# A change to a kernel

A Trainium2 kernel in Tile. Each change is traced through the code before it is run; then its result is given, and at the end why.

## The inputs

From the reference program:

~~~python
D_MODEL = 1024
BATCH = 1
SEQ = 128
DEPTH = 1
DEC_BATCH = 1
DEC_SEQ = 1024
PAST_LEN = 128
GRID_W = 64
N_HEADS = 8
N_KV_HEADS = 2
HEAD_DIM = 128
GROUP = N_HEADS // N_KV_HEADS
ATTN_WIDTH = N_HEADS * HEAD_DIM
KV_WIDTH = N_KV_HEADS * HEAD_DIM
POOL_WINDOWS = (2, 4, 8, 16)
N_POOL_GROUPS = 4
POOL_GROUP_DIM = 128
POOL_WIDTH = N_POOL_GROUPS * POOL_GROUP_DIM
IN_WIDTH = ATTN_WIDTH + 2 * KV_WIDTH + POOL_WIDTH + 2 * D_MODEL
SPLITS = (ATTN_WIDTH, ATTN_WIDTH + KV_WIDTH, ATTN_WIDTH + 2 * KV_WIDTH,
          ATTN_WIDTH + 2 * KV_WIDTH + POOL_WIDTH, ATTN_WIDTH + 2 * KV_WIDTH + POOL_WIDTH + D_MODEL)
D_FF = 2816
N_MOD = 9
ROPE_THETA = 10000.0
Q_BLOCK = 128
LN_EPS = 1e-6
RMS_EPS = 1e-6
ALPHA = (2.0 * DEPTH) ** 0.25
BETA = (8.0 * DEPTH) ** -0.25
kernel_name = "hybrid_flow_prefix_gqa_pool_macaron"
_drawn_inputs = setup_inputs
def setup_inputs(seed: int = 0) -> dict:
    key = jax.random.key(seed)
    ks = jax.random.split(key, 24)
    f32 = jnp.float32
    def nrm(k, shape, scale):
        return jax.random.normal(k, shape, f32) * scale
    return {
        'x_prompt': nrm(ks[0], (BATCH, SEQ, D_MODEL), 1.0),
        'x_sample': nrm(ks[1], (DEC_BATCH, DEC_SEQ, D_MODEL), 1.0),
        'cache_k': nrm(ks[2], (DEC_BATCH, DEPTH, PAST_LEN, N_KV_HEADS, HEAD_DIM), 1.0),
        'cache_v': nrm(ks[3], (DEC_BATCH, DEPTH, PAST_LEN, N_KV_HEADS, HEAD_DIM), 1.0),
        'c': nrm(ks[4], (DEC_BATCH, D_MODEL), 1.0),
        'c_ctx': nrm(ks[5], (D_MODEL,), 1.0),
        'w_mod': nrm(ks[6], (DEPTH, D_MODEL, N_MOD * D_MODEL), 0.1 * D_MODEL ** -0.5),
        'b_mod': nrm(ks[7], (DEPTH, N_MOD * D_MODEL), 0.01),
        'ln_g': 1.0 + nrm(ks[8], (DEPTH, 3, D_MODEL), 0.02),
        'ln_b': nrm(ks[9], (DEPTH, 3, D_MODEL), 0.02),
        'ffn1_w1': nrm(ks[10], (DEPTH, D_MODEL, 2 * D_FF), D_MODEL ** -0.5),
        'ffn1_w2': nrm(ks[11], (DEPTH, D_FF, D_MODEL), BETA * D_FF ** -0.5),
        'w_in': nrm(ks[12], (DEPTH, D_MODEL, IN_WIDTH), D_MODEL ** -0.5),
        'q_norm_g': 1.0 + nrm(ks[13], (DEPTH, HEAD_DIM), 0.02),
        'k_norm_g': 1.0 + nrm(ks[14], (DEPTH, HEAD_DIM), 0.02),
        'pool_w': nrm(ks[15], (DEPTH, N_POOL_GROUPS, POOL_GROUP_DIM, POOL_GROUP_DIM), POOL_GROUP_DIM ** -0.5),
        'pool_scale': 1.0 + nrm(ks[16], (DEPTH, POOL_WIDTH), 0.1),
        'w_up_attn': nrm(ks[17], (DEPTH, ATTN_WIDTH, D_MODEL), ATTN_WIDTH ** -0.5),
        'w_up_pool': nrm(ks[18], (DEPTH, POOL_WIDTH, D_MODEL), POOL_WIDTH ** -0.5),
        'w_out': nrm(ks[19], (DEPTH, D_MODEL, D_MODEL), BETA * D_MODEL ** -0.5),
        'ffn2_w1': nrm(ks[20], (DEPTH, D_MODEL, 2 * D_FF), D_MODEL ** -0.5),
        'ffn2_w2': nrm(ks[21], (DEPTH, D_FF, D_MODEL), BETA * D_FF ** -0.5),
    }
def setup_inputs(seed=0):
    import zlib
    import numpy as np
    out = dict(_drawn_inputs(seed))
    spreads = {}
    factors = {'cache_k': 8.0,
     'cache_v': 8.0,
     'c': 3.271,
     'b_mod': 3.966,
     'ffn1_w1': 5.971,
     'ffn1_w2': 5.94,
     'q_norm_g': 8.0,
     'k_norm_g': 8.213,
     'pool_w': 3.765,
     'pool_scale': 8.0,
     'w_up_attn': 8.0,
     'w_up_pool': 3.737,
     'w_out': 3.679,
     'ffn2_w1': 5.874,
     'ffn2_w2': 5.878}
    for name, (base, spread) in spreads.items():
        noise = np.random.default_rng([zlib.crc32(name.encode()), seed]).standard_normal(out[name].shape)
        drawn = base * np.exp(spread * noise) if base else spread * noise
        out[name] = __import__('jax').numpy.asarray(drawn.astype(out[name].dtype))
    for name, factor in factors.items():
        out[name] = (out[name] * factor).astype(out[name].dtype)
    return out
~~~

## The kernel

This version passes the check below. Parts that the changes do not touch are left out, as marked.

~~~python
from collections import deque
from contextlib import ExitStack
from functools import partial
import concourse.bass as bass
import concourse.tile as tile
from concourse import mybir
from concourse._compat import with_exitstack
from concourse.masks import make_identity
F32 = mybir.dt.float32
F32R = mybir.dt.float32r
BF16 = mybir.dt.bfloat16
AF = mybir.ActivationFunctionType
ALU = mybir.AluOpType
AX = mybir.AxisListType
P = 128
D = 1024
KC = 8
NF = 22
G = 3
GT = 384
NT = 1152
HD = 128
ALPHA = 2.0 ** 0.25
EPS = 1e-6
SCALE = float(HD) ** -0.5
WINDOWS = (2, 4, 8, 16)
CTX0 = 8
LAT0 = 8 + 128 + 16
PW = LAT0 + 1024 + 8
LAT, CTX = 0, 1
LAG = 3
DVE_KC = (1, 4, 6)
LATE = 3
ORDER = "SSSTVTVTV"
class Layer:
    def __init__(self, tc, a, ctx):
        self.tc, self.nc, self.a = tc, tc.nc, a
        self.side = deque()
        self.n = 0
        ep = ctx.enter_context
        self.const = ep(tc.tile_pool(name="const", bufs=1))
        self.ph = self.xs = self.hs = None
        self.feed = ep(tc.tile_pool(name="feed", bufs=1))
        self.mods = iter(())
        self.ps = ep(tc.tile_pool(name="ps", bufs=8, space=bass.MemoryType.PSUM))
        self.dram = ep(tc.tile_pool(name="dram", bufs=1, space=bass.MemoryType.DRAM))
    def name(self, s):
        self.n += 1
        return f"{s}_{self.n}"
    def add_side(self, gen):
        self.side.append(gen)
    def tick(self, n=1):
        for _ in range(n):
            while self.side:
                try:
                    next(self.side[0])
                    break
                except StopIteration:
                    self.side.popleft()
            else:
                next(self.mods, None)
    def flush(self):
        while self.side:
            self.tick()
    def bank(self):
        return self.ps.tile([P, 512], F32, tag="w", name=self.name("w"))
    def xslot(self, shape=(P, 2, GT)):
        return self.xs.tile(list(shape), F32R, tag="x", name=self.name("x"), bufs=12)
    def qslot(self):
        return self.hs.tile([P, 2, GT], F32, tag="q", name=self.name("q"), bufs=12)
    def kvslot(self, dt=F32R, shape=(P, 2, GT)):
        return self.hs.tile(list(shape), dt, tag="kv", name=self.name("kv"), bufs=12)
    def t(self, shape, tag, dt=F32, bufs=2, pool=None):
        return (pool or self.ph).tile(list(shape), dt, tag=tag, name=self.name(tag), bufs=bufs)
    def split(self, hi, lo, src):
        self.nc.scalar.activation(hi, src, AF.Copy)
        self.nc.vector.tensor_tensor(lo, src, hi.bitcast(F32), ALU.subtract)
    def load(self, out, src):
        self.last_load = self.nc.sync.dma_start(out, src).ins
    def raw_tile(self):
        return self.feed.tile([P, D], F32, tag="raw", name=self.name("raw"), bufs=5)
    def raw(self, src, n=D):
        r = self.raw_tile()[:, :n]
        self.load(r if len(src.shape) == 2 else r.rearrange("p (a b) -> p a b", a=src.shape[1]), src)
        return r
    def weight(self, src, n=D):
        r = self.raw(src, n)
        hi, lo = self.opnd()[:, :n], self.opnd()[:, :n]
        self.split(hi, lo, r)
        return hi, lo
    def mm3(self, out, lhs, rhs, start, stop):
        (lh, ll), (rh, rl) = lhs, rhs
        mm = partial(self.nc.tensor.matmul, skip_group_check=True)
        mm(out, lhsT=lh, rhs=rh, start=start, stop=False)
        mm(out, lhsT=lh, rhs=rl, start=False, stop=False)
        mm(out, lhsT=ll, rhs=rh, start=False, stop=stop)
    def transpose(self, out, src):
        self.nc.tensor.transpose(out, src, self.ident)
    def rows(self, t):
        return slice(t * P, (t + 1) * P)
    def setup(self):
        nc, a, c = self.nc, self.a, self.const
        self.sil_t = c.tile([P, 2, KC], F32, tag="silt", name="silt")
        nc.gpsimd.dma_start(self.sil_t, a["c_t"])
        ones = c.tile([1, P], F32, tag="ones", name="ones")
        nc.vector.memset(ones, 1.0)
        self.sil = []
        for cond in range(2):
            s = c.tile([P, D], F32, tag=f"sil{cond}", name=f"sil{cond}")
            row = self.raw_tile()
            nc.sync.dma_start(row[:1], a["c_rows"][cond])
            for h in range(2):
                cs = slice(h * 512, (h + 1) * 512)
                b = self.bank()
                nc.tensor.matmul(b, lhsT=ones, rhs=row[:1, cs], start=True, stop=True)
                nc.scalar.activation(s[:, cs], b, AF.Silu)
            self.sil.append(s)
        nc.scalar.activation(self.sil_t, self.sil_t, AF.Silu)
        self.bmod = c.tile([P, 72], F32, tag="bmod", name="bmod")
        nc.gpsimd.dma_start(self.bmod, a["b_mod"])
        self.ident = c.tile([P, P], F32, tag="ident", name="ident")
        make_identity(nc, self.ident)
        self.mhalf = c.tile([P, 16], F32, tag="mhalf", name="mhalf")
        nc.gpsimd.memset(self.mhalf, -0.5)
        self.mod = c.tile([P, 2, 72], F32, tag="mod", name="mod")
        self.modulators = [c.tile([P, 2, 2, KC], F32, tag=f"md{i}", name=f"md{i}") for i in range(3)]
        dd = lambda s, n: self.dram.tile(list(s), F32, tag=n, name=n)
        self.gate_d = [[dd((KC, P), f"gate{i}_{cond}") for cond in range(2)] for i in range(3)]
        self.x1_d = [dd((P, 3, D), f"x1_{g}") for g in range(G)]
        self.x2_d = [dd((P, D), "x2_c"), dd((P, 4, D), "x2_0"), dd((P, 4, D), "x2_1")]
        self.h_d = [[dd((P, 8, 2, 512), f"h{i}_{g}") for g in range(6)] for i in range(2)]
        self.fc_d = [dd((P, D), f"fc{i}") for i in range(2)]
        self.sg_d = [[dd((P, 2 * GT), f"sg_{g}_{d}") for d in range(KC)] for g in range(G)]
    def junk(self):
        if "tmp" in self.pools:
            return self.pools["tmp"].tile([P, D], BF16, tag="tmp", name=self.name("junk"), bufs=6)
        return self.t([P, D], "junk", dt=BF16, bufs=1)
    def mod_block(self, b, src):
        nc = self.nc
        w = self.raw(src)
        for cond in range(2):
            junk = self.junk()
            nc.vector.scalar_tensor_tensor(
                junk, w, 1.0, self.sil[cond], ALU.mult, ALU.mult,
                accum_out=self.mod[:, cond, b : b + 1],
            )
            yield
    def shift_scale(self, i, kind, cond, ks, m):
        b = self.bmod[:, (3 * i + kind) * KC + ks.start : (3 * i + kind) * KC + ks.stop]
        o = self.modulators[i][:, kind, cond, ks]
        if kind == 0:
            self.nc.vector.tensor_tensor(o, m, b, ALU.add)
        else:
            self.nc.vector.scalar_tensor_tensor(o, m, 1.0, b, ALU.add, ALU.add)
    def mod_head(self, kc):
        nc, a = self.nc, self.a
        if kc in DVE_KC:
            for part in range(2):
                col = part * KC + kc
                w = self.raw(a["w_mod_v"][DVE_KC.index(kc), part])
                for cond in range(2):
                    junk = self.junk()
                    m = self.mod[:, cond, col : col + 1]
                    nc.vector.scalar_tensor_tensor(
                        junk, w, 1.0, self.sil[cond], ALU.mult, ALU.mult, accum_out=m
                    )
                    self.shift_scale(0, part, cond, slice(kc, kc + 1), m)
            return
        acc = self.bank()
        unit = a["w_mod_h"][kc - sum(k < kc for k in DVE_KC)]
        for lo in range(0, KC, 4):
            w = self.raw(unit[:, lo : lo + 4].rearrange("p k c -> p (k c)")).rearrange("p (k c) -> p k c", k=4)
            for k in range(4):
                nc.tensor.matmul(
                    acc[:2, :256], lhsT=self.sil_t[:, :, lo + k], rhs=w[:, k, :],
                    start=lo + k == 0, stop=lo + k == KC - 1,
                )
        rows = self.pc()[:2, :256]
        nc.scalar.activation(rows, acc[:2, :256], AF.Copy)
        b = self.bank()
        for part in range(2):
            nc.tensor.transpose(b[:, 2 * part : 2 * part + 2], rows[:, part * P : (part + 1) * P], self.ident[:2, :2])
        for part in range(2):
            for cond in range(2):
                self.shift_scale(0, part, cond, slice(kc, kc + 1), b[:, 2 * part + cond : 2 * part + cond + 1])
    def mod_part(self, part):
        for b in range(part * KC, (part + 1) * KC):
            yield from self.mod_block(b, self.a["w_mod"][b - 2 * KC])
        nc, c = self.nc, self.const
        i, kind = divmod(part, 3)
        cols = slice(part * KC, (part + 1) * KC)
        for cond in range(2):
            m, b = self.mod[:, cond, cols], self.bmod[:, cols]
            if kind < 2:
                self.shift_scale(i, kind, cond, slice(0, KC), m)
            else:
                gt = c.tile([P, KC], F32, tag="gt", name=self.name("gt"), bufs=2)
                nc.vector.tensor_tensor(gt, m, b, ALU.add)
                if i != 1:
                    nc.vector.tensor_scalar(gt, gt, 0.5, None, ALU.mult)
                nc.gpsimd.dma_start(
                    self.gate_d[i][cond].rearrange("k p -> p k"), gt,
                    allow_slow_non_contiguous=True,
                )
        yield
    def modulate(self, slot, src, i, kc, g):
        m = self.raw_tile()[:, :GT]
        if g == 0:
            self.modulated(m[:, :P], src[:, :P], i, CTX, kc)
            self.modulated(m[:, P:], src[:, P:], i, LAT, kc)
        else:
            self.modulated(m, src, i, LAT, kc)
        self.split(slot[:, 0, :], slot[:, 1, :], m)
    def x_from_dram(self, src, i, g, out):
        for q in range(4):
            r = self.raw(src[g][:, :, q * 256 : (q + 1) * 256], 768)
            for k in range(2):
                b = self.bank()
                for t in range(3):
                    self.transpose(b[:, t * P : (t + 1) * P], r[:, t * 256 + k * P : t * 256 + (k + 1) * P])
                s = self.xslot()
                self.modulate(s, b[:, :GT], i, 2 * q + k, g)
                out.append(s)
                yield
    def norm_consts(self, i, pool):
        nc, a = self.nc, self.a
        lg = self.t([P, D], "lg", bufs=1, pool=pool)
        lb = self.t([P, D], "lb", bufs=1, pool=pool)
        with self.tc.issue_after(self.last_load):
            nc.sync.dma_start(lg, a["ln_g"][i].partition_broadcast(P))
            nc.sync.dma_start(lb, a["ln_b"][i].partition_broadcast(P))
        return lg, lb
    def norm_gates(self, i, pool):
        out = []
        for cond in range(2):
            t = self.t([P, D], f"gate{cond}", bufs=1, pool=pool)
            flat = self.gate_d[i][cond].rearrange("k p -> (k p)")
            self.nc.sync.dma_start(t, flat.partition_broadcast(P))
            out.append(t)
        return out
    def residual_norm(self, g, acc, *args):
        for j in range(3):
            yield from self.norm_tile(3 * g + j, (acc[0][j], acc[1][j]), *args)
    def norm_tile(self, t, acc, gates, aff, res_of, dst):
# ... lines 245 to 254 left out
        for h, cs in enumerate(halves):
            nc.vector.tensor_tensor(y[:, cs], acc[h], gate[:, cs], ALU.mult)
        yield
        nc.vector.scalar_tensor_tensor(y, res, ALPHA, y, ALU.mult, ALU.add, accum_out=mu)
        nc.vector.tensor_scalar(mu, mu, -1.0 / D, None, ALU.mult)
        nc.scalar.activation(res, y, AF.Square, bias=mu, accum_out=rs)
        nc.gpsimd.tensor_scalar(rs, rs, 1.0 / D, EPS, ALU.mult, ALU.add)
        nc.gpsimd.tensor_tensor(rs, rs, self.mhalf[:, 0:1], ALU.pow)
        yield
        nc.vector.scalar_tensor_tensor(y, y, mu, lg, ALU.add, ALU.mult)
        yield
        nc.vector.scalar_tensor_tensor(y, y, rs, lb, ALU.mult, ALU.add)
        nc.gpsimd.dma_start(dst(t), y)
        yield
    def open_pools(self, stack, name, tags):
        tile_pool = lambda t: self.tc.tile_pool(name=f"{name}_{t}", bufs=1, reuse_waits="tile")
        self.pools = {t: stack.enter_context(tile_pool(t)) for t in tags}
        self.ph = None
    def opnd(self):
        return self.pools["op"].tile([P, 1024], F32R, tag="op", name=self.name("op"), bufs=self.op_bufs)
    def tsum(self):
        return self.pools["ts"].tile([P, 2, 512], F32, tag="ts", name=self.name("ts"), bufs=2)
    def tmp(self):
        return self.pools["tmp"].tile([P, 512], F32, tag="tmp", name=self.name("tmp"), bufs=6)
    def pc(self, dt=F32):
        return self.pools["pc"].tile([P, 512], dt, tag="pc", name=self.name("pc"), bufs=12)
    def parted(self, src, tag, bufs):
        t = self.pools[tag].tile([P, 2, 512], F32R, tag=tag, name=self.name(tag), bufs=bufs)
        self.split(t[:, 0, :], t[:, 1, :], src)
        return t[:, 0, :], t[:, 1, :]
    def wide(self, src, n=1024):
        if n == 512:
            o = self.opnd()
            hi, lo = o[:, :512], o[:, 512:]
        else:
            hi, lo = self.opnd(), self.opnd()
        self.split(hi, lo, src)
        return hi, lo
    def flat(self, t):
        return t.rearrange("p a b -> p (a b)")
    def modulated(self, out, src, i, cond, kc):
        md = self.modulators[i]
        self.nc.scalar.activation(
            out, src, AF.Identity, bias=md[:, 0, cond, kc : kc + 1], scale=md[:, 1, cond, kc : kc + 1]
        )
    def piece_input(self, n, kc):
        m = self.pc()
        self.nc.sync.dma_start(m, self.a["x_l"][n, kc])
        self.modulated(m, m, 0, LAT, kc)
        return m
    def piece_dram(self, n, kc):
        r = self.raw(self.x2_d[1 + n][:, :, kc * P : (kc + 1) * P], 512)
        b = self.bank()
        for t in range(4):
            self.transpose(b[:, t * P : (t + 1) * P], r[:, t * P : (t + 1) * P])
        m = self.pc()
        self.modulated(m, b, 2, LAT, kc)
        return m
    def first_operand(self, piece, kc):
        self.A["A11" if kc < 4 else "A12"].append(self.parted(piece(0, kc), "ax", 8))
    def sum_operands(self, piece, k):
        tt = self.nc.vector.tensor_tensor
        s, r = piece(1, k), piece(1, k + 4)
        tt(s, s, r, ALU.add)
        self.A["S1"].append(self.parted(s, "b1", 8))
        tt(s, s, piece(0, k), ALU.subtract)
        self.A["S2"].append(self.parted(s, "b1", 8))
        return s, r, piece(0, k + 4)
    def last_operands(self, s, r, x):
        tt = self.nc.vector.tensor_tensor
        tt(x, x, s, ALU.subtract)
        self.A["S4"].append(self.parted(x, "b2", 12))
        tt(s, r, s, ALU.subtract)
        self.A["S3"].append(self.parted(s, "b2", 12))
        self.A["A22"].append(self.parted(r, "b2", 12))
    def ctx_x(self, x, i, kcs):
        for kc in kcs:
            m = self.pc()[:, :P]
            self.modulated(m, x[kc], i, CTX, kc)
            ks = slice(kc % 4 * P, (kc % 4 + 1) * P)
            self.split(self.xc[kc // 4][0][:, ks], self.xc[kc // 4][1][:, ks], m)
    def ctx_up(self, b, w, kc, n):
        hi, lo = self.wide(self.raw(w, 2 * n), 2 * n)
        ks = slice(kc % 4 * P, (kc % 4 + 1) * P)
        xh, xl = self.xc[kc // 4]
        for s in range(2):
            ns = slice(s * n, (s + 1) * n)
            self.mm3(b[s][:, :n], (xh[:, ks], xl[:, ks]), (hi[:, ns], lo[:, ns]), kc == 0, kc == KC - 1)
            yield
    def ctx_ffn(self, i, x, w1c, w1t, w2):
        nc = self.nc
        self.xc = [(self.pc(F32R), self.pc(F32R)) for _ in range(2)]
        x()
        yield
        acc = None
        for c in range(6):
            n = 256 if c == 5 else 512
            banks = [self.bank(), self.bank()]
            for kc in range(KC):
                yield from self.ctx_up(banks, w1t[kc] if c == 5 else w1c[c, kc], kc, n)
            h = self.pc()
            nc.scalar.activation(h[:, :n], banks[0][:, :n], AF.Silu)
            nc.vector.tensor_tensor(h[:, :n], h[:, :n], banks[1][:, :n], ALU.mult)
            if acc is None:
                acc = [self.bank(), self.bank()]
            b = self.bank()
            for j in range(n // P):
                self.transpose(b[:, j * P : (j + 1) * P], h[:, j * P : (j + 1) * P])
            hh, hl = self.pc(F32R), self.pc(F32R)
            self.split(hh[:, :n], hl[:, :n], b[:, :n])
            yield
            for j in range(n // P):
                f = 4 * c + j
                js = slice(j * P, (j + 1) * P)
                hi, lo = self.wide(self.raw(w2[f]))
                for d in range(2):
                    ds = slice(d * 512, (d + 1) * 512)
                    self.mm3(acc[d], (hh[:, js], hl[:, js]), (hi[:, ds], lo[:, ds]), f == 0, f == NF - 1)
                    yield
        for d in range(2):
            o = self.pc()
            nc.scalar.activation(o, acc[d], AF.Copy)
            nc.gpsimd.dma_start(self.fc_d[i][:, d * 512 : (d + 1) * 512], o)
            yield
    def up_unit(self, b, name, w, k, start, stop):
        ks = slice(k * P, (k + 1) * P)
        self.mm3(b, (w[0][:, ks], w[1][:, ks]), self.A[name][k], start, stop)
    def up_prod(self, b, name, w, start, ticks=1):
        for k in range(4):
            self.up_unit(b, name, w, k, start and k == 0, k == 3)
        self.tick(ticks)
        next(self.mods, None)
    def keep_h(self, m, n, h, h_d):
        f, kh = m % 11, m // 11
        self.nc.gpsimd.dma_start(h_d[f // 2][:, 2 * kh + n, f % 2, :], h)
    def h_sums(self, m, h1, h2, h_d):
        if m < 11:
            return
        nc = self.nc
        tt = nc.vector.tensor_tensor
        g, j = divmod(m - 11, 2)
        r = self.raw(h_d[g][:, 0:2, j, :])
        s2, s1 = r[:, :512], r[:, 512:]
        tt(s1, s1, h2, ALU.add)
        tt(s2, s1, s2, ALU.subtract)
        nc.gpsimd.dma_start(h_d[g][:, 4:6, j, :], r.rearrange("p (a b) -> p a b", a=2))
        for w, h in ((6, h1), (7, h2)):
            s = self.pc()
            tt(s, h, s2, ALU.subtract)
            nc.gpsimd.dma_start(h_d[g][:, w, j, :], s)
    def up_pair(self, m, w1, h_d):
        nc = self.nc
        add, sub = (partial(nc.vector.tensor_tensor, op=o) for o in (ALU.add, ALU.subtract))
        halves = lambda t: (t[:, :512], t[:, 512:])
        ra, rb = self.raw(w1[2 * m]), self.raw(w1[2 * m + 1])
        (b11, b21), (b12, b22) = halves(ra), halves(rb)
        hi, lo = self.wide(ra)
        Y = self.bank()
        self.up_prod(Y, "A11", (hi[:, :512], lo[:, :512]), True)
        s1 = self.tmp()
        nc.scalar.activation(s1, Y, AF.Copy)
# ... lines 416 to 418 left out
        sub(t[:, 1, :], b22, t[:, 0, :])
        t12 = self.wide(self.flat(t))
        Z = self.bank()
        self.up_prod(Z, "A12", (hi[:, 512:], lo[:, 512:]), True, 2)
        add(s1, Z, s1)
        nc.scalar.activation(s1, s1, AF.Silu)
        yield
        w22 = self.wide(b22, 512)
        X = self.bank()
        self.up_prod(X, "S1", [halves(w)[0] for w in t12], True)
        s5 = self.tmp()
        nc.scalar.activation(s5, X, AF.Copy)
        yield
        sub(b11, t[:, 1, :], b11)
        sub(b21, b21, t[:, 1, :])
        t34 = self.wide(ra)
        self.up_prod(Y, "S2", [halves(w)[1] for w in t12], False, 2)
        u2 = self.tmp()
        nc.scalar.activation(u2, Y, AF.Copy)
# ... lines 438 to 445 left out
        yield
        self.up_prod(Y, "A22", [halves(w)[1] for w in t34], False)
        sa = self.tmp()
        nc.scalar.activation(sa, Y, AF.Silu)
        nc.vector.tensor_tensor(s5, s5, sa, ALU.mult)
        self.keep_h(m, 1, s5, h_d)
        self.h_sums(m, u2, s5, h_d)
        yield
    def lead(self, w1, h_d, piece, make):
        nc = self.nc
        add, sub = (partial(nc.vector.tensor_tensor, op=o) for o in (ALU.add, ALU.subtract))
        copy = lambda out, b: nc.scalar.activation(out, b, AF.Copy)
        R = range(4)
        half = lambda ab, p, row: w1[2 * p + ab][:, row * 512 : (row + 1) * 512]
        part = lambda ab, p, row: self.raw(half(ab, p, row), 512)
        def prod(b, name, w, start):
            for k in range(4):
                self.up_unit(b, name, w, k, start and k == 0, k == 3)
        W = [self.wide(part(0, p, 0), 512) for p in R]
        Y = [self.bank() for p in R]
        for kc in range(4):
            make(kc)
            self.first_operand(piece, kc)
            for p in R:
                self.up_unit(Y[p], "A11", W[p], kc, kc == 0, kc == 3)
        s1 = [self.tmp() for p in R]
        for p in R:
            copy(s1[p], Y[p])
        W = [self.wide(part(0, p, 1), 512) for p in R]
        Z = [self.bank() for p in range(2)]
        S = []
        for k in range(4):
            make(4 + k)
            self.first_operand(piece, 4 + k)
            for p in range(2):
                self.up_unit(Z[p], "A12", W[p], k, k == 0, k == 3)
            S.append(self.sum_operands(piece, k))
        for p in R:
            if p >= 2:
                Z.append(self.bank())
                prod(Z[p], "A12", W[p], True)
            add(s1[p], Z[p], s1[p])
            nc.scalar.activation(s1[p], s1[p], AF.Silu)
        ts = [self.tsum() for _ in range(2)]
        T = [ts[p // 2][:, p % 2, :] for p in R]
        X, s5 = [], []
        for p in R:
            r = self.raw_tile()
            for ab in range(2):
                self.load(r[:, ab * 512 : (ab + 1) * 512], half(ab, p, 0))
            sub(T[p], r[:, 512:], r[:, :512])
            X.append(self.bank())
            prod(X[p], "S1", self.wide(T[p], 512), True)
        for p in R:
            r = part(1, p, 1)
            sub(T[p], r, T[p])
            prod(Y[p], "S2", self.wide(T[p], 512), False)
            self.last_operands(*S[p])
        for p in R:
            s5.append(self.pc())
            copy(s5[p], X[p])
            u2 = self.tmp()
            copy(u2, Y[p])
            prod(X[p], "S4", self.wide(part(1, p, 1), 512), False)
            add(u2, X[p], u2)
            nc.vector.tensor_tensor(u2, u2, s1[p], ALU.mult)
            self.keep_h(p, 0, u2, h_d)
        for p in R:
            r = part(0, p, 0)
            sub(r, T[p], r)
            prod(Y[p], "S3", self.wide(r, 512), False)
            add(s5[p], Y[p], s5[p])
            r = part(0, p, 1)
            sub(r, r, T[p])
            prod(Y[p], "A22", self.wide(r, 512), False)
            sa = self.tmp()
            nc.scalar.activation(sa, Y[p], AF.Silu)
            nc.vector.tensor_tensor(s5[p], s5[p], sa, ALU.mult)
            self.keep_h(p, 1, s5[p], h_d)
    def up(self, w1, h_d):
        cur = self.up_pair(4, w1, h_d)
        next(cur), next(cur)
        for m in range(4, NF):
            nxt = self.up_pair(m + 1, w1, h_d) if m + 1 < NF else iter(())
            for _ in range(3):
                next(cur)
            next(nxt, None)
            next(cur)
            next(nxt, None)
            next(cur)
            cur = nxt
    def down(self, i, w2, h_d, norms, order, half, last):
        nc = self.nc
        add, sub = (partial(nc.vector.tensor_tensor, op=o) for o in (ALU.add, ALU.subtract))
        groups = [(f, min(2, 11 - f)) for f in range(0, 11, 2)]
        ops = lambda: self.pools["so"].tile([P, 1024], F32R, tag="so", name=self.name("so"), bufs=14 if last else 6)
        where = {"M1": 0, "M2": 2, "M4": 3, "M6": 4, "M5": 5, "M3": 6, "M7": 7}
        chain = [None] * len(groups)
        def left(name, g):
            c = groups[g][1]
            r = self.raw(h_d[g][:, where[name], :c, :], c * 512)
            hi, lo = ops()[:, : c * 512], ops()[:, : c * 512]
            self.split(hi, lo, r)
            return hi, lo
        def weights(f, c, kh, cols):
            r = self.raw_tile()
            for j in range(c):
                self.load(r[:, j * 512 : (j + 1) * 512], w2[11 * kh + f + j][:, cols * 512 : (cols + 1) * 512])
            return r[:, : c * 512]
        def right(name, g):
# ... lines 556 to 572 left out
            return hi, lo
        def unit(acc, S, T, c, j, first, end):
            js = lambda k: slice(k * 512 + j * P, k * 512 + (j + 1) * P)
            for k in range(c):
                ks = slice(k * 512, (k + 1) * 512)
                self.mm3(acc[j], (S[0][:, js(k)], S[1][:, js(k)]), (T[0][:, ks], T[1][:, ks]), first and k == 0, end and k == c - 1)
        def product(name, acc, start, done, tail=2, ticks=1):
            kept = []
            for g, (f, c) in enumerate(groups):
                S, T = left(name, g), right(name, g)
# ... lines 583 to 595 left out
        X = [self.bank() for _ in range(4)]
        Y = [self.bank() for _ in range(4)]
# ... lines 598 to 604 left out
        def done2(j):
            copy(y2[j][:, 0, :], Y[j])
            self.add_side(norm(half[1] + j, y2[j]))
        product("M4", Y, False, done2)
        product("M3", X, False, lambda j: add(y1[j][:, 1, :], X[j], y1[j][:, 1, :]), ticks=3)
        Z = [self.bank() for _ in range(4)]
        def done1(j):
            add(y1[j][:, 0, :], Z[j], y1[j][:, 0, :])
            g = norm(half[0] + j, y1[j], fine=last and j == 3)
            if last:
                for _ in g:
                    pass
            else:
                self.add_side(g)
# ... lines 619 to 622 left out
    def ctx_sum(self, i):
        y = self.t([P, 2, 512], "yc", bufs=1)
        with self.tc.issue_after(self.last_load):
            self.nc.sync.dma_start(self.flat(y), self.fc_d[i])
        return y
    def norms(self, i, res_of, dst):
        nc, a = self.nc, self.a
        lg, lb, gl, gc = (self.t([P, D], "nc", bufs=4) for _ in range(4))
        with self.tc.issue_after(self.last_load):
            nc.sync.dma_start(lg, a["ln_g"][i].partition_broadcast(P))
            nc.sync.dma_start(lb, a["ln_b"][i].partition_broadcast(P))
            for cond, t in ((CTX, gc), (LAT, gl)):
                nc.sync.dma_start(t, self.gate_d[i][cond].rearrange("k p -> (k p)").partition_broadcast(P))
        def norm(t, y, fine=False):
            y = self.flat(y)
            gate = gc if t == 0 else gl
            res = self.t([P, D], "res", bufs=2)
            with self.tc.issue_after(self.last_load):
                nc.sync.dma_start(res, res_of(t))
            rs = self.t([P, 1], "rs")
            mu = self.t([P, 1], "mu")
            nc.vector.tensor_tensor(y, y, gate, ALU.mult)
            yield
            nc.vector.scalar_tensor_tensor(y, res, ALPHA, y, ALU.mult, ALU.add, accum_out=mu)
            nc.vector.tensor_scalar(mu, mu, -1.0 / D, None, ALU.mult)
            nc.scalar.activation(res, y, AF.Square, bias=mu, accum_out=rs)
            nc.gpsimd.tensor_scalar(rs, rs, 1.0 / D, EPS, ALU.mult, ALU.add)
            nc.gpsimd.tensor_tensor(rs, rs, self.mhalf[:, 0:1], ALU.pow)
            yield
            for cs in [slice(0, 512), slice(512, D)] if fine else [slice(0, D)]:
                nc.vector.scalar_tensor_tensor(y[:, cs], y[:, cs], mu, lg[:, cs], ALU.add, ALU.mult)
                nc.vector.scalar_tensor_tensor(y[:, cs], y[:, cs], rs, lb[:, cs], ALU.mult, ALU.add)
                (nc.sync if last_stage(i) else nc.gpsimd).dma_start(dst(t)[:, cs], y[:, cs])
            yield
        return norm
    def ffn(self, i, head, res_of, dst, order, half, beside=None):
        a, tc = self.a, self.tc
        s = str(1 + i // 2)
        h_d = self.h_d[i // 2]
        self.op_bufs = 8
        tags = ("op", "pc", "ax", "tmp", "b1", "ts", "b2") if i == 0 else ("op", "tmp", "pc", "b1", "ts", "b2", "ax")
        with ExitStack() as st:
            self.open_pools(st, "up" + s, tags)
            self.A = {n: [] for n in ("A11", "A12", "A22", "S1", "S2", "S3", "S4")}
            piece, make, ctx_x, mods = head()
            self.lead(a["w1_" + s], h_d, piece, make)
            self.mods = mods
            self.add_side(self.ctx_ffn(i // 2, ctx_x, a["w1c_" + s], a["w1t_" + s], a["w2_" + s]))
            self.up(a["w1_" + s], h_d)
            self.flush()
            for _ in self.mods:
                pass
        if beside:
            beside()
        with ExitStack() as st:
            self.open_pools(st, "down" + s, ("op", "tc", "so", "y", "rest") if i == 0 else ("op", "tc", "y", "rest", "so"))
            self.ph = self.pools["rest"]
            self.down(i // 2, a["w2_" + s], h_d, lambda: self.norms(i, res_of, dst), order, half, last_stage(i))
    def head_input(self):
        nc, a = self.nc, self.a
        def ctx_x():
            for q in range(4):
                x = self.pc()
                nc.sync.dma_start(x[:, :256], a["x_c"][q])
                self.ctx_x({q: x[:, :P], q + 4: x[:, P:256]}, 0, (q, q + 4))
        def mods():
            for part in range(2, 5):
                yield from self.mod_part(part)
        return self.piece_input, self.mod_head, ctx_x, mods()
    def head_dram(self):
        def ctx_x():
            r = self.raw(self.x2_d[0])
            for k in range(0, KC, 4):
                b = self.bank()
                for j in range(4):
                    self.transpose(b[:, j * P : (j + 1) * P], r[:, (k + j) * P : (k + j + 1) * P])
                self.ctx_x({k + j: b[:, j * P : (j + 1) * P] for j in range(4)}, 2, range(k, k + 4))
        return self.piece_dram, lambda kc: None, ctx_x, self.mod_part(8)
    def x2_of(self, t):
        return self.x2_d[0] if t == 0 else self.x2_d[1 + (t - 1) // 4][:, (t - 1) % 4]
    def down_unit(self, acc, w, lhs, j, first, last):
        js = slice(j * P, (j + 1) * P)
        for part, wi, f, l in ((0, 0, first, False), (0, 1, False, False), (1, 0, False, last)):
            for h in range(2):
                self.nc.tensor.matmul(
                    acc[h][j], lhsT=lhs[:, part, js], rhs=w[wi][:, h * 512 : (h + 1) * 512], start=f, stop=l
                )
    def group_down(self, units, lhs):
        acc = [[self.bank() for _ in range(3)] for _ in range(2)]
        n = units.shape[0]
        for kc in range(n):
            w = self.weight(units[kc])
            self.tick()
            for j in range(3):
                self.down_unit(acc, w, lhs[kc], j, kc == 0, kc == n - 1)
        return acc
    def mixer_in(self, first, pool):
        nc, a, tc = self.nc, self.a, self.tc
        self.kT = [(self.kvslot(), self.kvslot()) for _ in range(G)]
        self.v = [(self.kvslot(shape=(P, 3, 256)), self.kvslot(shape=(P, 3, 256))) for _ in range(G)]
        self.kc_T = pool.tile([P, 2, P], F32, tag="kcT", name="kcT")
        self.vc = [pool.tile([P, 256], F32R, tag=f"vc{i}", name=f"vc{i}") for i in range(2)]
        with tc.tile_pool(name="pq", bufs=2, reuse_waits="tile") as pq:
            self.ph = pq
            qg = pq.tile([P, 2, HD], F32, tag="qg", name="qg", bufs=1)
            nc.sync.dma_start(qg[:, 0, :], a["q_norm_g"].partition_broadcast(P))
            nc.sync.dma_start(qg[:, 1, :], a["k_norm_g"].partition_broadcast(P))
            for i in range(4):
                nc.gpsimd.memset(self.pin[i][:, :CTX0], 0.0)
                nc.gpsimd.memset(self.pin[i][:, CTX0 + P : LAT0], 0.0)
                nc.gpsimd.memset(self.pin[i][:, PW - 8 :], 0.0)
            ck = pq.tile([P, 2, P], F32, tag="kvs", name="ck")
            nc.sync.dma_start(ck, a["cache_k"])
            self.split(self.kT[0][0][:, :, :P], self.kT[0][1][:, :, :P], ck)
            cv = pq.tile([P, 256], F32, tag="kvs", name="cv")
# ... lines 738 to 747 left out
    def rope_table(self, t, w, qg, pq):
        nc = self.nc
        cs = self.t([P, 2, 64], "cs", pool=pq)
        nc.sync.dma_start(cs, self.a["rope"][:, t])
        tb = self.t([P, 4, 64], "tb", pool=pq)
        for k, (trig, half) in enumerate(((0, 0), (1, 1), (1, 0), (0, 1))):
            nc.gpsimd.tensor_tensor(tb[:, k, :], cs[:, trig, :], qg[:, w, half * 64 : half * 64 + 64], ALU.mult)
        return tb
    def rms_scale(self, ss, n, scale):
        nc = self.nc
        r = self.t([P, 8], "rr")
        nc.gpsimd.tensor_scalar(r[:, :n], ss, 1.0 / HD, EPS, ALU.mult, ALU.add)
        nc.gpsimd.tensor_tensor(r[:, :n], r[:, :n], self.mhalf[:, :n], ALU.pow)
        if scale != 1.0:
            nc.gpsimd.tensor_scalar(r[:, :n], r[:, :n], scale, None, ALU.mult)
        return r[:, :n]
    def rope(self, x, o, tb, nh, pq):
        nc = self.nc
        bc = lambda k: tb[:, k, :].unsqueeze(1).broadcast_to([P, nh, 64])
        x1, x2 = x[:, :, :64], x[:, :, 64:]
        for dst, y1, y2, k, op in ((o[:, :, :64], x1, x2, 0, ALU.subtract), (o[:, :, 64:], x1, x2, 2, ALU.add)):
            tt = self.t([P, 8, 64], "rt", pool=pq, bufs=1)[:, :nh, :]
            nc.vector.tensor_tensor(dst, y1, bc(k), ALU.mult)
            nc.vector.tensor_tensor(tt, y2, bc(k + 1), ALU.mult)
            nc.vector.tensor_tensor(dst, dst, tt, op)
# ... lines 773 to 833 left out
    def feature_block(self, w, xT):
        wh, wl = self.weight(w)
        acc = self.bank()
        for kc in range(KC):
            if kc == 2:
                self.tick()
            ks = slice(kc * P, (kc + 1) * P)
            x = xT[kc]
            self.mm3(acc[:, :GT], (wh[:, ks], wl[:, ks]), (x[:, 0, :], x[:, 1, :]), kc == 0, kc == KC - 1)
        return acc
    def project(self, g, xT, qg, pq, nxt):
        nc, a = self.nc, self.a
        def pin(i):
            acc = self.feature_block(a["w_pin"][i], xT)
            dst = self.pin[i]
            if g == 0:
                nc.scalar.activation(dst[:, CTX0 : CTX0 + P], acc[:, :P], AF.Copy)
                nc.scalar.activation(dst[:, LAT0 : LAT0 + 256], acc[:, P:GT], AF.Copy)
            else:
                o = LAT0 + g * GT - P
                nc.scalar.activation(dst[:, o : o + GT], acc[:, :GT], AF.Copy)
        for i in range(4 if g + 1 < G else 4 - LATE):
            pin(i)
        def keyvals():
            kv = [self.bank() for _ in range(3)]
            for u in range(4):
                wh, wl = self.weight(a["w_kv"][u])
                self.tick()
                for k2 in range(2):
                    kc = 2 * u + k2
                    ws = slice(k2 * 512, (k2 + 1) * 512)
                    for j in range(3):
                        js = slice(j * P, (j + 1) * P)
                        self.mm3(kv[j], (xT[kc][:, 0, js], xT[kc][:, 1, js]), (wh[:, ws], wl[:, ws]), kc == 0, kc == KC - 1)
            self.add_side(self.keys(g, kv, qg, pq))
        def gate(d):
            sg = self.t([P, 2, GT], "sg")
            for s in range(2):
                acc = self.feature_block(a["w_gate"][2 * d + s], xT)
                nc.scalar.activation(sg[:, s, :], acc[:, :GT], AF.Sigmoid)
            nc.gpsimd.dma_start(self.sg_d[g][d], sg.rearrange("p a b -> p (a b)"))
# ... lines 875 to 892 left out
            def late():
                for i in range(4 - LATE, 4):
                    pin(i)
                    yield
            self.late = late()
    def pooling(self, pool):
        nc, a = self.nc, self.a
        pwh, pwl = self.weight(a["pool_w"], 4 * P)
        psc = pool.tile([P, 4], F32, tag="psc", name="psc")
        nc.sync.dma_start(psc, a["pool_scale"])
        edge = pool.tile([P, 4, 16], F32, tag="edge", name="edge")
# ... lines 904 to 983 left out
    def scores(self, t, hp, s, qh, ql):
# ... lines 985 to 987 left out
        S = []
# ... lines 989 to 1007 left out
    def probs(self, s, pr, pT):
        for c in range(G):
            b = self.bank()
            for j in range(3):
                self.transpose(b[:, j * P : (j + 1) * P], pr[:, c, j * P : (j + 1) * P])
            ph, pl = pT[c]
            self.split(ph[:, :, s, :], pl[:, :, s, :], b[:, :GT].rearrange("p (j t) -> p j t", j=3))
            yield
# ... lines 1016 to 1033 left out
    def attention(self, pool):
# ... lines 1035 to 1038 left out
        def start(k):
            if k >= len(pairs):
                return
            t, hp = pairs[k]
            g, j = divmod(t, 3)
            qh = self.t([P, 2, P], "qh", dt=F32R, pool=self.mix)
            ql = self.t([P, 2, P], "ql", dt=F32R, pool=self.mix)
            self.split(qh, ql, self.q[g][hp][:, :, j * P : (j + 1) * P])
            st[k] = [qh, ql, None]
# ... lines 1048 to 1051 left out
        V = nothing
        for n in range(n2 + LAG + 2):
# ... lines 1054 to 1056 left out
            S = T = nothing
            if n < n2:
                S = self.scores(*pairs[k], s, st[k][0], st[k][1])
            m = n - LAG
            if 0 <= m < n2:
# ... lines 1062 to 1064 left out
                T = self.probs(sm, pr.pop(m), st[km][2])
            m = n - LAG - 2
            if m >= 0 and m % 2 == 0:
                V = self.values(*pairs[m // 2], st.pop(m // 2)[2])
# ... lines 1069 to 1085 left out
        for kc in range(KC):
# ... lines 1087 to 1108 left out
    def run(self):
# ... lines 1110 to 1112 left out
        with ExitStack() as right:
            def beside():
                self.xs = right.enter_context(tc.tile_pool(name="xs", bufs=1, side="right", reuse_waits="tile"))
# ... lines 1116 to 1124 left out
    def mixer(self, x):
        tc = self.tc
        with tc.tile_pool(name="pin", bufs=1, reuse_waits="tile") as pool, tc.tile_pool(
            name="hs", bufs=1, reuse_waits="tile"
        ) as self.hs:
            self.pin = [pool.tile([P, PW], F32, tag=f"pin{i}", name=f"pin{i}") for i in range(4)]
            self.q = [[self.qslot() for _ in range(4)] for _ in range(G)]
            with tc.tile_pool(name="mix", bufs=1, reuse_waits="tile") as mix:
                self.mix = mix
                def mods():
                    for part in (5, 6, 7):
                        yield from self.mod_part(part)
                self.mods = mods()
                self.mixer_in(x, mix)
                with tc.tile_pool(name="at", bufs=1, reuse_waits="tile") as ap:
                    self.ph = ap
                    self.attention(ap)
            with tc.tile_pool(name="uo", bufs=1, reuse_waits="tile") as ap:
# ... lines 1143 to 1153 left out
def last_stage(i):
    return i == 2
@with_exitstack
def layer_kernel(ctx: ExitStack, tc: tile.TileContext, a):
    Layer(tc, a, ctx).run()
_OUTS = {"y": (NT, D), "new_k": (P, 256), "new_v": (P, 256)}
def _layout(inputs):
# ... lines 1161 to 1163 left out
    def cols(w, nb):
        k = w.shape[0] // P
        return con(w.reshape(k, P, nb, P).transpose(2, 1, 0, 3)).reshape(nb, P, k * P)
    def paired(w):
        b = cols(w, w.shape[1] // P)
        n = b.shape[0] // 2
        return con(b.reshape(2, n, P, -1).transpose(1, 0, 2, 3)).reshape(2 * n, P, -1)
    def chunks(w, at, n, width):
        b = w.reshape(KC, P, 2, -1)[..., at : at + n * width].reshape(KC, P, 2, n, width)
        return con(b.transpose(3, 0, 1, 2, 4)).reshape(n, KC, P, 2 * width)
    x = np.concatenate([f["x_prompt"][0], f["x_sample"][0]], axis=0)
    w_in = f["w_in"][0]
    wm = f["w_mod"][0]
# ... lines 1177 to 1230 left out
def kernel(**inputs):
# ... lines 1232 to 1235 left out
    a = {k: nc.dram_tensor(k, v.shape, F32, kind="ExternalInput").ap() for k, v in arrays.items()}
    for k, shape in _OUTS.items():
        a[k] = nc.dram_tensor(k, shape, F32, kind="ExternalOutput").ap()
# ... lines 1239 to 1249 left out
~~~

## The check

Each version is built for the chip and then run in the instruction-level simulator with its race detector on. The run must end, and the outputs must be finite and agree with the reference within bounds. A version can fail by a data race, a semaphore race, a deadlock, NaN or inf, wrong values, a read of memory that it has not written, or a refusal by the build. The simulator fills memory that was never written with NaN and refuses most reads of bytes that still belong to an earlier tile. Tile gives a tile its slot at its first write; tiles of one tag take their slots in the order in which the code first writes them, while other ready work may be reordered; a deadlock over slots is found when the kernel is built.

## Change 1, to the kernel above

~~~diff
--- before.py
+++ after.py
@@ -101,20 +101,10 @@
     def setup(self):
         nc, a, c = self.nc, self.a, self.const
         self.sil_t = c.tile([P, 2, KC], F32, tag="silt", name="silt")
-        nc.gpsimd.dma_start(self.sil_t, a["c_t"])
-        ones = c.tile([1, P], F32, tag="ones", name="ones")
-        nc.vector.memset(ones, 1.0)
-        self.sil = []
-        for cond in range(2):
-            s = c.tile([P, D], F32, tag=f"sil{cond}", name=f"sil{cond}")
-            row = self.raw_tile()
-            nc.sync.dma_start(row[:1], a["c_rows"][cond])
-            for h in range(2):
-                cs = slice(h * 512, (h + 1) * 512)
-                b = self.bank()
-                nc.tensor.matmul(b, lhsT=ones, rhs=row[:1, cs], start=True, stop=True)
-                nc.scalar.activation(s[:, cs], b, AF.Silu)
-            self.sil.append(s)
+        nc.sync.dma_start(self.sil_t, a["c_t"])
+        self.ones = c.tile([1, P], F32, tag="ones", name="ones")
+        nc.vector.memset(self.ones, 1.0)
+        self.sil = [c.tile([P, D], F32, tag=f"sil{cond}", name=f"sil{cond}") for cond in range(2)]
         nc.scalar.activation(self.sil_t, self.sil_t, AF.Silu)
         self.bmod = c.tile([P, 72], F32, tag="bmod", name="bmod")
         nc.gpsimd.dma_start(self.bmod, a["b_mod"])
@@ -131,6 +121,17 @@
         self.h_d = [[dd((P, 8, 2, 512), f"h{i}_{g}") for g in range(6)] for i in range(2)]
         self.fc_d = [dd((P, D), f"fc{i}") for i in range(2)]
         self.sg_d = [[dd((P, 2 * GT), f"sg_{g}_{d}") for d in range(KC)] for g in range(G)]
+    def spread(self, cond, rows):
+        for h, row in enumerate(rows):
+            b = self.bank()
+            self.nc.tensor.matmul(b, lhsT=self.ones, rhs=row[:1], start=True, stop=True)
+            self.nc.scalar.activation(self.sil[cond][:, h * 512 : (h + 1) * 512], b, AF.Silu)
+    def head_chunk(self, src):
+        tag = "b2" if self.chunks < 12 else "b1"
+        self.chunks += 1
+        w = self.pools[tag].tile([P, D], F32, tag=tag, name=self.name("wm"), bufs=12 if tag == "b2" else 8)
+        self.load(w if len(src.shape) == 2 else w.rearrange("p (a b) -> p a b", a=src.shape[1]), src)
+        return w
     def junk(self):
         if "tmp" in self.pools:
             return self.pools["tmp"].tile([P, D], BF16, tag="tmp", name=self.name("junk"), bufs=6)
@@ -157,7 +158,7 @@
         if kc in DVE_KC:
             for part in range(2):
                 col = part * KC + kc
-                w = self.raw(a["w_mod_v"][DVE_KC.index(kc), part])
+                w = self.head_chunk(a["w_mod_v"][DVE_KC.index(kc), part])
                 for cond in range(2):
                     junk = self.junk()
                     m = self.mod[:, cond, col : col + 1]
@@ -169,7 +170,7 @@
         acc = self.bank()
         unit = a["w_mod_h"][kc - sum(k < kc for k in DVE_KC)]
         for lo in range(0, KC, 4):
-            w = self.raw(unit[:, lo : lo + 4].rearrange("p k c -> p (k c)")).rearrange("p (k c) -> p k c", k=4)
+            w = self.head_chunk(unit[:, lo : lo + 4].rearrange("p k c -> p (k c)")).rearrange("p (k c) -> p k c", k=4)
             for k in range(4):
                 nc.tensor.matmul(
                     acc[:2, :256], lhsT=self.sil_t[:, :, lo + k], rhs=w[:, k, :],
@@ -317,11 +318,13 @@
         s, r = piece(1, k), piece(1, k + 4)
         tt(s, s, r, ALU.add)
         self.A["S1"].append(self.parted(s, "b1", 8))
-        tt(s, s, piece(0, k), ALU.subtract)
+        return s, r
+    def next_operand(self, piece, k, s, r):
+        self.nc.vector.tensor_tensor(s, s, piece(0, k), ALU.subtract)
         self.A["S2"].append(self.parted(s, "b1", 8))
-        return s, r, piece(0, k + 4)
-    def last_operands(self, s, r, x):
+    def last_operands(self, piece, k, s, r):
         tt = self.nc.vector.tensor_tensor
+        x = piece(0, k + 4)
         tt(x, x, s, ALU.subtract)
         self.A["S4"].append(self.parted(x, "b2", 12))
         tt(s, r, s, ALU.subtract)
@@ -383,7 +386,8 @@
         for k in range(4):
             self.up_unit(b, name, w, k, start and k == 0, k == 3)
         self.tick(ticks)
-        next(self.mods, None)
+        if name in ("A12", "S2", "A22"):
+            next(self.mods, None)
     def keep_h(self, m, n, h, h_d):
         f, kh = m % 11, m // 11
         self.nc.gpsimd.dma_start(h_d[f // 2][:, 2 * kh + n, f % 2, :], h)
@@ -461,25 +465,30 @@
         def prod(b, name, w, start):
             for k in range(4):
                 self.up_unit(b, name, w, k, start and k == 0, k == 3)
+        def ready(kc):
+            make(kc)
+            self.first_operand(piece, kc)
+        ready(0)
         W = [self.wide(part(0, p, 0), 512) for p in R]
         Y = [self.bank() for p in R]
         for kc in range(4):
-            make(kc)
-            self.first_operand(piece, kc)
+            ready(kc + 1)
+            if kc == 2:
+                W2 = [self.wide(part(0, p, 1), 512) for p in R]
             for p in R:
                 self.up_unit(Y[p], "A11", W[p], kc, kc == 0, kc == 3)
+        W = W2
         s1 = [self.tmp() for p in R]
         for p in R:
             copy(s1[p], Y[p])
-        W = [self.wide(part(0, p, 1), 512) for p in R]
         Z = [self.bank() for p in range(2)]
         S = []
         for k in range(4):
-            make(4 + k)
-            self.first_operand(piece, 4 + k)
+            if k < 3:
+                ready(5 + k)
+            S.append(self.sum_operands(piece, k))
             for p in range(2):
                 self.up_unit(Z[p], "A12", W[p], k, k == 0, k == 3)
-            S.append(self.sum_operands(piece, k))
         for p in R:
             if p >= 2:
                 Z.append(self.bank())
@@ -496,11 +505,12 @@
             sub(T[p], r[:, 512:], r[:, :512])
             X.append(self.bank())
             prod(X[p], "S1", self.wide(T[p], 512), True)
+            self.next_operand(piece, p, *S[p])
         for p in R:
             r = part(1, p, 1)
             sub(T[p], r, T[p])
             prod(Y[p], "S2", self.wide(T[p], 512), False)
-            self.last_operands(*S[p])
+            self.last_operands(piece, p, *S[p])
         for p in R:
             s5.append(self.pc())
             copy(s5[p], X[p])
@@ -688,7 +698,17 @@
         def mods():
             for part in range(2, 5):
                 yield from self.mod_part(part)
-        return self.piece_input, self.mod_head, ctx_x, mods()
+        self.chunks = 0
+        rows = [self.pc() for _ in range(4)]
+        for h, row in enumerate(rows):
+            nc.sync.dma_start(row[:1], a["c_rows"][h // 2][:, h % 2 * 512 : (h % 2 + 1) * 512])
+        def make(kc):
+            if kc == 0:
+                self.spread(0, rows[:2])
+            self.mod_head(kc)
+            if kc == 0:
+                self.spread(1, rows[2:])
+        return self.piece_input, make, ctx_x, mods()
     def head_dram(self):
         def ctx_x():
             r = self.raw(self.x2_d[0])
~~~

### Trace

1. The hunks, in order.
 - `setup`: the `c_t` load moves to the sync queue; `ones` becomes `self.ones`; `sil` tiles are only declared; the row loads (tag "raw") and the broadcast matmuls leave.
 - New `spread` (PSUM tag "w", writes `self.sil`) and `head_chunk` (tags "b2", then "b1", 4 KiB tiles).
 - `mod_head`: two loads move from "raw" to `head_chunk`.
 - `sum_operands` is split: `next_operand` makes S2, and `last_operands` now calls `piece(0, k + 4)` itself.
 - `up_prod`: `self.mods` advances only for three names.
 - `lead`: `ready`, one step ahead; `W2` is built at kc 2; `next_operand` goes in the X loop; `last_operands` takes `piece`.
 - `head_input`: four "pc" rows, a `make` closure and the chunk counter.

2. Who writes `self.sil` before it is read? `ready(0)` calls `make(0)`: `spread(0, rows[:2])`, then `mod_head(0)`, then `spread(1, rows[2:])`. Column 0 is not in `DVE_KC`, so `mod_head(0)` reads only `sil_t`. The first reader of `self.sil` is `mod_head(1)`, inside `ready(1)`, after all four halves are written. `self.sil_t` is loaded and then activated in place, in code order. Closed.

3. `spread` operands: `lhsT` is `[1, 128]`, `rhs` is `row[:1]`, `[1, 512]`, and the output is one 512-column fp32 bank. Both inputs are in SBUF, and only the partition that the DMA writes is read. The slice `a["c_rows"][h // 2][:, ...]` needs a leading row axis. `_layout` is left out; the old destination `row[:1]`, `[1, 1024]`, fits such an axis. No fault is claimed here.

4. Does `ready` visit each column in time? `ready(0)`; the loop at kc 0..3 calls `ready(1)` to `ready(4)`; the k loop calls `ready(5)` to `ready(7)` at k 0..2. At k = 0 `A12[0]` exists from `ready(4)`, and at k = 3 `A12[3]` exists from `ready(7)`. `sum_operands(piece, 3)` needs modulators 3 and 7, both set. Closed.

5. Slots of "b2" and "b1". There are eight columns with two chunks each, so 16 chunks: 12 in "b2" (columns 0 to 5) and 4 in "b1" (columns 6 and 7). "b2" then takes S4, S3 and A22, 12 tiles, after the chunks' readers. "b1" gets S1[0], two chunks, S1[1], two chunks, S1[2], S1[3]: 8 slots. The four S2 tiles need the four chunk slots while S1 stays live. Would rotation hand out S1[0]'s slot? `ctx_ffn` keeps four "pc" tiles in `self.xc` while far more than 12 others pass through that tag, so slots come from whatever is free. Both tile shapes are 4 KiB. Closed.

6. "op" has `op_bufs = 8`. `W` holds four, and `W2` at kc 2 takes the other four while `W` still serves kc 2 and 3. `W` is free before the X loop, and `W2` after the last "A12" product. Exactly 8. Closed.

7. "pc" has 12. The S list now holds s and r only, 8 tiles after k = 3, plus one short-lived piece. The four `rows` are done after `ready(0)`. Closed.

8. `mods` advance less often, but `for _ in self.mods: pass` drains what remains in `ffn`. Closed.

9. PSUM, tag "w", `bufs=8`, for `head_input`. Y holds 4, Z 2, and `mod_head` at most 2: 8 in all. Afterwards `piece_input` uses a DMA and "pc", with no bank. So the moved `piece` calls cost no bank there.

10. The same `lead` also serves the head `head_dram`, whose `piece` is `piece_dram`. That function does `b = self.bank()` and transposes into it. Where do its calls now fall?
 - Y[0..3] are written by "A11" and written again by `prod(Y[p], "S2", ..., False)` and `prod(Y[p], "A22", ..., False)`. Their last reader is the final loop's `activation(sa, Y[p], AF.Silu)`. They are 4 live banks throughout.
 - Z[0..3] end at `add(s1[p], Z[p], s1[p])`, so they free 4 banks.
 - The X loop does `X.append(self.bank())` for each p. Each X[p] lives to `add(u2, X[p], u2)`, after the "S4" product.

11. Trips of the X loop with that head.
 - p = 0: Y 4 + X 1 = 5 live. `next_operand(piece, 0, ...)` takes a sixth, released after its modulation.
 - p = 1: 6 live, plus one.
 - p = 2: 7 live, plus one, making 8.
 - p = 3: X[3] makes 8 live. `next_operand(piece, 3, ...)` calls `piece_dram(0, 3)`, whose transpose is the first write of a ninth bank.

12. Can any bank come free for it? X[0] is released only after `prod(X[0], "S4", ...)`, which reads S4[0..3]; S4[0] comes from `last_operands`, written later, which calls `piece(0, 4)` and so wants a bank behind the waiting one. Y[p] is released only after "S2", "S3" and "A22". "S2" needs S2[3], which is the very result of the waiting piece. First writes of one tag go in code order, so no later tile can go first. The wait closes on itself.

13. Did the earlier arrangement meet this? There `sum_operands` made `piece(0, k)` and `piece(0, k + 4)` with Y 4 and Z 2 live, at 7 banks with the piece. The move creates the ninth. The Trainium skill's PSUM page gives 8 banks of 2 KiB per partition, and the fp32 `[P, 512]` tile fills one, so nothing is left over.

14. Is `head_dram` really used? `run` is left out, but `ffn` selects names by `1 + i // 2`, `last_stage(i)` is i == 2, and `head_dram` modulates with index 2 and returns `self.mod_part(8)`. It is the head of the second feed-forward stage.

15. Weighing: steps 2 to 9 close for the first stage. In the second stage the bank demand of step 11 is fixed by code order and holds on every schedule. The forecast is that slot allocation finds a cycle over PSUM tag "w" at the fourth `next_operand`, a deadlock reported when the kernel is built.

Verdict before the run: it deadlocks (chance of passing: 4 in 100).

### Result

The version deadlocked.

~~~text
DeadlockException: Deadlock detected!
Tile w_3361_17394 (needed by I-17395, InstMatmult from kernel.py::98) is waiting for a slot of tag 'w' of pool 'ps' (bufs=8); all of that tag's slots are held by w_3258_16959, w_3259_16960, w_3260_16961, w_3261_16962, w_3337_17277, w_3344_17310, w_3351_17343, w_3358_17376.
Tile raw_3398_17561 (needed by I-17562, InstDMACopy from kernel.py::79) is waiting for a slot of tag 'raw' of pool 'feed' (bufs=5); all of that tag's slots are held by raw_3360_17392, raw_3366_17423, raw_3374_17461, raw_3382_17499, raw_3390_17537.
If the tiles on a line above must be live at the same time, raise bufs= for their tag or give some of them another tag.
  line 1259, in kernel: with tile.TileContext(nc, schedule_with_timeline_sim=True) as tc:
~~~

## Trying a fix

Step 11 found it: w_3361 is the fourth S2 piece's bank, against w_3258 to w_3261 (Y) and four X banks. The pieces in `last_operands` have the same slip. The repair must make both kinds before `X[3]`'s first write; moving the calls ahead of each "S1" product does.

~~~diff
--- before.py
+++ after.py
@@ -504,12 +504,12 @@
                 self.load(r[:, ab * 512 : (ab + 1) * 512], half(ab, p, 0))
             sub(T[p], r[:, 512:], r[:, :512])
+            self.next_operand(piece, p, *S[p])
+            self.last_operands(piece, p, *S[p])
             X.append(self.bank())
             prod(X[p], "S1", self.wide(T[p], 512), True)
-            self.next_operand(piece, p, *S[p])
         for p in R:
             r = part(1, p, 1)
             sub(T[p], r, T[p])
             prod(Y[p], "S2", self.wide(T[p], 512), False)
-            self.last_operands(piece, p, *S[p])
         for p in R:
             s5.append(self.pc())
~~~

At p = 3 the live banks are four of Y and three of X, so each piece takes the eighth and frees it after modulation; `X[3]` follows. "pc" holds at most eight of s and r plus one piece, "b1" eight and "b2" twelve operands. S2 is still split before s is overwritten. The remaining risk is a fault in either stage that the deadlock hid, which the unchanged tags and steps 2 to 9 make unlikely. Chance of passing: 88 in 100.

The patched version passed the check.

The passing run shows that making both kinds of piece before `X[3]` is first written is enough, and that the tags hold; that both moves are needed rests on the bank count, since no run tests either move alone, and the patched version was not run on a chip. The patch cures the fault for the check. It gives up the change's later places for `next_operand`, after each "S1" product, and for `last_operands`, after each "S2" product. Moving only `piece(0, k + 4)` ahead would not do: the fourth `next_operand` would still want a ninth bank.

## Why change 1 failed

The code's bank lifetimes and Tile's first-write order decide the case: a helper that needs a bank may not wait behind tiles whose release depends on its result. The same rule covers `piece(0, k + 4)`, since "S4" frees `X`. The 'raw' line is a consequence: pieces without a bank keep their sources. Before the change, `sum_operands` made both kinds while no `X` existed.

On a chip. The build stops while the instructions are being ordered, so no program exists and nothing reaches a chip.

The trace in hindsight. Steps 10 to 12 decided it and hold. Step 12 also covers `last_operands`, whose call of `piece(0, 4)` wants a bank behind the waiting one; the fix had to move that call too.

Step 14 reached the second stage without `run`; the bank and raw pattern in the message fits `piece_dram`, which supports that inference. Step 5's slot reuse in "b1" was inferred from another tag, and step 3 left the `c_rows` shape to the omitted `_layout`. The patched version keeps both and passed, which bears them out, though no run isolates either.

To carry over. When a call that takes a slot is moved, count the slots of its tag, here PSUM banks, that are live at its new place, for each helper that the code may be given, and check whether any holder can be freed before that call's result is used.
